# A change to a kernel

A Trainium2 kernel in raw Bass. Each change is traced through the code before it is run; then its result is given, and at the end why.

## The inputs

From the reference program:

~~~python
D_MODEL = 1024
BATCH = 1
SEQ = 512
DEPTH = 2
HEAD_DIM = 64
NSA_HEADS = 16
NSA_GROUPS = 2
NSA_HPG = NSA_HEADS // NSA_GROUPS
NSA_WIDTH = NSA_HEADS * HEAD_DIM
CMP_BLOCK = 32
CMP_STRIDE = 16
CMP_HIDDEN = 2 * HEAD_DIM
SEL_BLOCK = 64
SEL_TOPK = 8
WINDOW = 512
SEL_Q_BLOCK = 64
FOX_HEADS = 16
FOX_WIDTH = FOX_HEADS * HEAD_DIM
Q_BLOCK = 128
ROPE_THETA = 10000.0
RMS_EPS = 1e-6
NEG_INF = -1e30
FORCED_SCORE = 1e4
SPLITS = (
    NSA_WIDTH,
    3 * 2 * NSA_GROUPS * HEAD_DIM,
    3 * NSA_HEADS,
    NSA_WIDTH,
    FOX_WIDTH,
    FOX_WIDTH,
    FOX_WIDTH,
    FOX_HEADS,
    FOX_WIDTH,
    2 * D_MODEL,
)
IN_COLS = sum(SPLITS)
kernel_name = 'nsa_fox_gated_hybrid'
_drawn_inputs = setup_inputs
def setup_inputs(seed: int = 0) -> dict:
    key = jax.random.key(seed)
    ks = jax.random.split(key, 14)
    f32 = jnp.float32
    def nrm(k, shape, scale):
        return jax.random.normal(k, shape, f32) * scale
    return {
        'x': nrm(ks[0], (BATCH, SEQ, D_MODEL), 1.0),
        'norm_g': 1.0 + nrm(ks[1], (DEPTH, D_MODEL), 0.01),
        'w_in': nrm(ks[2], (DEPTH, D_MODEL, IN_COLS), D_MODEL ** -0.5),
        'b_forget': jax.random.uniform(ks[3], (DEPTH, FOX_HEADS), f32, 1.0, 5.0),
        'cmp_pe_k': nrm(ks[4], (DEPTH, CMP_BLOCK, HEAD_DIM), 0.1),
        'cmp_w1_k': nrm(ks[5], (DEPTH, CMP_BLOCK * HEAD_DIM, CMP_HIDDEN), (CMP_BLOCK * HEAD_DIM) ** -0.5),
        'cmp_w2_k': nrm(ks[6], (DEPTH, CMP_HIDDEN, HEAD_DIM), CMP_HIDDEN ** -0.5),
        'cmp_pe_v': nrm(ks[7], (DEPTH, CMP_BLOCK, HEAD_DIM), 0.1),
        'cmp_w1_v': nrm(ks[8], (DEPTH, CMP_BLOCK * HEAD_DIM, CMP_HIDDEN), (CMP_BLOCK * HEAD_DIM) ** -0.5),
        'cmp_w2_v': nrm(ks[9], (DEPTH, CMP_HIDDEN, HEAD_DIM), CMP_HIDDEN ** -0.5),
        'w_proj_nsa': nrm(ks[10], (DEPTH, NSA_WIDTH, D_MODEL), NSA_WIDTH ** -0.5),
        'w_proj_fox': nrm(ks[11], (DEPTH, FOX_WIDTH, D_MODEL), FOX_WIDTH ** -0.5),
        'w_out': nrm(ks[12], (DEPTH, D_MODEL, D_MODEL), D_MODEL ** -0.5),
        'final_g': 1.0 + nrm(ks[13], (D_MODEL,), 0.01),
    }
def setup_inputs(seed=0):
    import zlib
    import numpy as np
    out = dict(_drawn_inputs(seed))
    spreads = {}
    factors = {'norm_g': 8.0,
     'cmp_pe_k': 8.0,
     'cmp_w1_k': 2.826,
     'cmp_w2_k': 2.778,
     'cmp_pe_v': 4.951,
     'final_g': 5.485}
    for name, (base, spread) in spreads.items():
        noise = np.random.default_rng([zlib.crc32(name.encode()), seed]).standard_normal(out[name].shape)
        drawn = base * np.exp(spread * noise) if base else spread * noise
        out[name] = __import__('jax').numpy.asarray(drawn.astype(out[name].dtype))
    for name, factor in factors.items():
        out[name] = (out[name] * factor).astype(out[name].dtype)
    return out
~~~

## The kernel

This version passes the check below. Parts that the changes do not touch are left out, as marked.

~~~python
from contextlib import ExitStack
import numpy as np
import concourse.bass as bass
from concourse import mybir
F32 = mybir.dt.float32
F32R = mybir.dt.float32r
ALU = mybir.AluOpType
ACT = mybir.ActivationFunctionType
AX_X = mybir.AxisListType.X
P = 128
T = 512
D = 1024
DEPTH = 2
HD = 64
HEADS = 16
PAIRS = HEADS // 2
GROUPS = 2
KT = D // P
QT = T // P
CMP_BLOCK, CMP_STRIDE = 32, 16
N_CMP = (T - CMP_BLOCK) // CMP_STRIDE + 1
N_PAD = 32
# ... lines 23 to 28 left out
C_QA = 0
C_KV = C_QA + D
C_G = C_KV + 3 * 2 * GROUPS * HD
C_ZA = C_G + 3 * HEADS
C_QB = C_ZA + D
C_KB = C_QB + D
C_VB = C_KB + D
C_F = C_VB + D
C_ZB = C_F + HEADS
C_RA = C_ZB + D
C_RB = C_RA + D
# ... lines 40 to 46 stand in the diff
SM_RING = 4
CB_PARTS = 10
C_PLACE = 2 * CJ * P + 2 * HD + GROUPS * T + 2 * CJ * GROUPS * N_PAD + 4 * GROUPS * N_PAD
# ... lines 50 to 55 stand in the diff
    while sum(max(0.0, level - b) for b in busy) < total:
        level += 0.05
    cum, done = [], 0.0
    for b in busy:
        done += max(0.0, level - b)
        cum.append(min(total, int(done)))
    cum[-1] = total
    return cum
# ... lines 64 to 67 left out
class Plan:
    def __init__(self, last=False):
        self.last = last
        self.slots = CYCLE_STEPS + (LAG_PV if last else 0)
        busy = [0.0] * self.slots
        for s in range(self.slots):
            for lags, cost in (((-1,), self.score_cost), (both(s, LAG_TURN), self.turn_cost),
                               (both(s, LAG_PV), self.value_cost)):
                for lag in lags:
                    if not last or s - lag < CYCLE_STEPS:
# ... lines 78 to 86 stand in the diff
    @staticmethod
    def score_cost(n):
        if n < 2 * len(NSA_ORDER) and NSA_ORDER[n % 8][1] == 0:
            return SCORE_COST[NSA_ORDER[n % 8]]
        return (1.0, 1.0, 1.5, 2.0)[NSA_ORDER[n % 8][1] if n < 16 else n % QT]
    @staticmethod
    def turn_cost(n):
        return (0.5, 1.0, 1.5, 2.0)[NSA_ORDER[n % 8][1] if n < 16 else n % QT]
    @staticmethod
    def value_cost(n):
        return 5.6 if (n % 8 in (4, 7) if n < 16 else n % QT == QT - 1) else 0.0
class Cycle:
    def __init__(self, l, i, g, first=False, last=False, next_g=None):
# ... lines 100 to 109 stand in the diff
        if s < 16:
            return self.nsa, s
        if s < CYCLE_STEPS:
            return self.fox, s - 16
        return None if self.last else (Pair(True, self.l, self.i + 1, self.next_g), s - CYCLE_STEPS)
class Pair:
    def __init__(self, nsa, l, i, group):
        self.nsa, self.l, self.i, self.g = nsa, l, i, group
# ... lines 118 to 123 left out
    def at(self, s):
        if not self.nsa:
            return divmod(s, QT)
        a, qt = NSA_ORDER[s % 8]
        return 2 * (s // 8) + a, qt
# ... lines 129 to 143 left out
def bass_trunk(nc, x, norm_g, w_in, b_forget, pe_k, w1_k, w2_k, pe_v, w1_v, w2_v, w_nsa, w_fox,
               w_out, final_g, rope_c, rope_s, out):
    ctx = ExitStack()
    with ctx:
        scope = [ctx]
        def sb(name, shape, dt=F32):
            return scope[-1].enter_context(nc.sbuf_tensor(name, shape, dt))
        def psum(name, shape):
            return ctx.enter_context(nc.psum_tensor(name, shape, F32))
        def sem(name):
            return ctx.enter_context(nc.semaphore(name))
# ... lines 155 to 158 left out
        squared, rstd_t = norm_small[:, 0:QT], norm_small[:, QT:2 * QT]
# ... lines 160 to 166 left out
        u_hi = sb("u_hi", [P, KT, T], F32R)
        u_lo = sb("u_lo", [P, KT, T], F32R)
        rstd = sb("rstd", [P, T])
        w_raw = sb("w_raw", [P, 2, KT, P])
        w_hi = sb("w_hi", [P, 2, KT, P], F32R)
        w_lo = sb("w_lo", [P, 2, KT, P], F32R)
# ... lines 173 to 176 left out
        ident = sb("ident", [P, P])
# ... lines 178 to 180 left out
        v_raw = sb("v_raw", [P, T])
        vcb = sb("vcb", [P, GROUPS, 2, P], F32R)
        with ExitStack() as own_place:
            scope.append(own_place)
            y_all = [sb(f"y_all{n}", [P, PAIRS, T]) for n in range(2)]
# ... lines 186 to 191 stand in the diff
        with ExitStack() as own_place:
            scope.append(own_place)
# ... lines 194 to 205 left out
        with ExitStack() as own_place:
            scope.append(own_place)
            xT = sb("xT", [P, KT, T])
            scope.pop()
        with ExitStack() as own:
# ... lines 211 to 217 stand in the diff
            kf_hi = sb("kf_hi", [P, 2, T], F32R)
# ... lines 219 to 224 left out
            z_silu = sb("z_silu", [P, 2, T])
# ... lines 226 to 270 left out
        acc = [psum(f"acc{n}", [P, T]) for n in range(2)]
        scores = [psum(f"scores{n}", [P, T]) for n in range(2)]
        turned = [psum(f"turned{n}", [P, T]) for n in range(2)]
        o_pair = psum("o_pair", [P, T])
        misc = psum("misc", [P, T])
# ... lines 276 to 294 left out
        X_DVE, X_ACT = KT // 2, KT // 2
        x_saved = sem("x_saved")
        x_back = sem("x_back")
        w_landed = [sem(f"w_landed{n}") for n in range(2)]
        w_hi_done = sem("w_hi_done")
        w_lo_done = sem("w_lo_done")
        unit_mm = sem("unit_mm")
# ... lines 302 to 313 left out
        raw_done = sem("raw_done")
# ... lines 315 to 319 left out
        v_raw_done = sem("v_raw_done")
# ... lines 321 to 326 stand in the diff
        c_blk_done = sem("c_blk_done")
# ... lines 328 to 330 left out
        c_out_mm = sem("c_out_mm")
        cb_ready = sem("cb_ready")
# ... lines 333 to 336 left out
        g_turned = sem("g_turned")
        gates_done = sem("gates_done")
        f_step = sem("f_step")
        f_exp = sem("f_exp")
        f_saved = sem("f_saved")
# ... lines 342 to 361 left out
        z_raw_done = sem("z_raw_done")
# ... lines 363 to 387 left out
        w_view = w_in.rearrange("l (k p) c -> p l k c", p=P)
# ... lines 389 to 393 left out
        F_ROWS, F_OWN = slice(GF // 2, GF), slice(3 * HEADS, GF)
        def apart(eng):
# ... lines 396 to 413 stand in the diff
            return kf_hi[:, stream], kf_lo[:, stream]
# ... lines 415 to 438 left out
        def turned_tiles(s, qt):
            bank = turned[s % 2][:, 0:P * (qt + 1)]
# ... lines 441 to 443 left out
        def _(sp):
            def load(src, l, col, width, half, par, free=None):
                sp.wait_ge(w_lo_done, 2 * half + par + 1 if free is None else free)
# ... lines 447 to 452 stand in the diff
                                 w1.rearrange("l (j p) h -> p l j h", p=P)[:, bass.ds(l, 1), j]
                                 ).then_inc(c_landed[a], 16)
            def load_second(l, a, w2):
                sp.dma_start(c_w2[:, a:a + 1, :],
                             w2.rearrange("l h d -> h l d")[:, bass.ds(l, 1)]).then_inc(c_landed[a], 16)
            for n in range(4):
                if n == 1:
                    load(w_view, 0, *KV_UNITS[0], 0, 0)
                cols = slice(D // 4 * n, D // 4 * n + D // 4)
                sp.dma_start(x_nat[:, :, cols], x[0].rearrange("(i p) d -> p i d", p=P)[:, :, cols]
                             ).then_inc(x_landed[n], 16)
            for l in range(DEPTH):
                base = l * (U_ALL // 2)
                def kv(n, **more):
                    if (l, n) != (0, 0):
                        load(w_view, l, *KV_UNITS[n], base + n // 2, n % 2, **more)
                kv(0)
                kv(1)
                for to, n in ((gf_raw[:, :, 0:3 * HEADS], 2), (gf_raw[:, :, 3 * HEADS:GF], 3)):
                    col, width = KV_UNITS[n]
# ... lines 473 to 477 left out
                kv(5, free=2 * base + 4)
# ... lines 479 to 499 stand in the diff
                with sp.Fori(1, KT) as e:
# ... lines 501 to 521 left out
        def _(pool):
# ... lines 523 to 612 left out
            def body(cycle):
                plan, l, i = cycle.plan, cycle.l, cycle.i
                todo = {}
                def at(slot, what):
                    todo.setdefault(slot, []).append(what)
                at(0, lambda: bias_of(cycle.fox))
                at(2, lambda: compressed_shift(cycle.nsa.m))
                at(4, lambda: compressed_scale(cycle.nsa.m, i))
                if not cycle.first:
                    at(10, lambda: gate_output(Pair(False, l, i - 1, cycle.g)))
                at(CYCLE_STEPS + 1 if cycle.last else 16 + LAG_PV + 3, lambda: gate_output(cycle.nsa))
                if cycle.last:
                    at(CYCLE_STEPS + LAG_PV, lambda: gate_output(cycle.fox))
                else:
                    at(plan.end[2] + 4, lambda: q_sin(l * 10 + 3 + i))
                    at(plan.end[2] + 5, lambda: q_sum(l * 10 + 3 + i))
                for s in range(max([plan.slots] + [k + 1 for k in todo])):
                    if s < plan.slots and s - LAG_SCALE < CYCLE_STEPS and cycle.step(s - LAG_SCALE):
                        scale_step(*cycle.step(s - LAG_SCALE))
                    for what in todo.get(s, []):
                        what()
            for l in range(DEPTH):
# ... lines 635 to 659 left out
                apart(pool)
                pool.dma_start(f_dram[:, 0, :], f_hi[F_OWN, :]).then_inc(f_saved, 16)
# ... lines 662 to 668 stand in the diff
        @block.scalar
        def _(act):
            elsewhere = [0]
            def split_hi(half, par, width=P, wait=True):
                act.wait_ge(w_landed[par], 16 * (half + 1 - elsewhere[0]))
                if wait:
                    act.wait_ge(unit_mm, 2 * half + par - 1)
                act.activation(w_hi[:, par, :, 0:width], w_raw[:, par, :, 0:width],
                               ACT.Copy).then_inc(w_hi_done, 1)
# ... lines 678 to 734 left out
            def v_round(n, to):
                act.wait_ge(v_turned, n + 1)
                act.activation(to, misc[:, :].rearrange("p (k s d) -> p s k d", k=QT, s=2),
                               ACT.Copy).then_inc(v_hi_done, 1)
            def z_tanh_of(r, b):
                act.wait_ge(z_raw_done, r + 2)
                act.wait_ge(z_done, r + 1)
                act.activation(z_th[:, :], z_silu[:, b, :], ACT.Tanh, scale=0.5).then_inc(z_th_done, 1)
            def gate_tanh(l, e, par):
                act.wait_ge(m_raw_done, 2 * (KT * l + e) + par + 1)
                act.activation(m_th[:, e % 2, par, :], m_th[:, e % 2, par, :], ACT.Tanh, scale=0.5)\
                    .then_inc(m_th_done, 1)
            def body(cycle):
                plan, l, i, nsa, fox = cycle.plan, cycle.l, cycle.i, cycle.nsa, cycle.fox
                todo = {}
                def at(slot, what):
                    todo.setdefault(slot, []).append(what)
# ... lines 752 to 764 left out
                if not cycle.last:
                    for lag, what in ((2, lambda: swap_copy(c, (0, 1))),
                                      (3, lambda: swap_copy(c, (2, 3))),
# ... lines 768 to 778 stand in the diff
                    act.wait_ge(s_max, t + 1)
# ... lines 780 to 797 left out
                at(16 + LAG_PV + 1, lambda: lower_half(nsa, 1))
# ... lines 799 to 805 stand in the diff
                def cmp_exponent():
                    act.wait_ge(cmp_pool, 3 * m + 1)
                    act.activation(pc[:, :, :], pc[:, :, :], ACT.Exp, scale=SCALE).then_inc(cmp_exp, 1)
# ... lines 809 to 866 left out
            for l in range(DEPTH):
                half0 = l * (U_ALL // 2)
                def kv(n):
                    return half0 + n // 2, n % 2
# ... lines 871 to 908 left out
                act.activation(f_hi[F_ROWS, :], f_b[F_ROWS, :], ACT.Copy).then_inc(f_exp, 1)
                compression_tanh(1)
                swap_copy(l * 10 + 2, (0, 1), src=qk_raw)
                split_hi(*kv(8))
                swap_copy(l * 10 + 2, (2, 3), src=qk_raw)
# ... lines 914 to 923 stand in the diff
                        act.activation(yt_hi[mixer][:, k:k + 2, :], y_all[mixer][:, k:k + 2, :],
                                       ACT.Copy).then_inc(yt_hi_done, 1)
# ... lines 926 to 1020 left out
        def _(dve):
            def split_lo(half, par, width=P):
                dve.wait_ge(w_hi_done, 2 * half + par + 1)
                dve.tensor_tensor(w_lo[:, par, :, 0:width], w_raw[:, par, :, 0:width],
                                  w_hi[:, par, :, 0:width], ALU.subtract).then_inc(w_lo_done, 1)
# ... lines 1026 to 1060 left out
            def v_of(half, par, to, waits):
                dve.wait_ge(unit_mm, 2 * half + par + 1)
                for s, value in waits:
                    dve.wait_ge(s, value)
                scaled(to, acc[par][:, :]).then_inc(v_raw_done, 1)
            def z_raw_of(half, par, r, b):
                dve.wait_ge(unit_mm, 2 * half + par + 1)
                dve.wait_ge(y_mul, r + 1)
                scaled(z_silu[:, b, :], acc[par][:, :]).then_inc(z_raw_done, 1)
            def gate_of(half, l, e, par):
                dve.wait_ge(unit_mm, 2 * half + par + 1)
                scaled(m_th[:, e % 2, par, :], acc[par][:, :]).then_inc(m_raw_done, 1)
# ... lines 1073 to 1108 left out
            def v_rest(n, to, hi):
                dve.wait_ge(v_hi_done, n + 1)
                dve.tensor_tensor(to, misc[:, :].rearrange("p (k s d) -> p s k d", k=QT, s=2), hi,
                                  ALU.subtract).then_inc(v_lo_done, 1)
            def z_silu_of(r, b):
                dve.wait_ge(z_th_done, r + 1)
                dve.scalar_tensor_tensor(z_silu[:, b, :], z_th[:, :], 1.0, z_silu[:, b, :],
                                         ALU.add, ALU.mult).then_inc(z_done, 1)
            def body(cycle):
                plan, l, i, nsa, fox = cycle.plan, cycle.l, cycle.i, cycle.nsa, cycle.fox
                todo = {}
                def at(slot, what):
# ... lines 1121 to 1128 stand in the diff
                def qk_of(n):
                    half, par = cycle.unit(n)
                    dve.wait_ge(unit_mm, 2 * half + par + 1)
# ... lines 1132 to 1144 left out
                if not cycle.last:
                    c = l * 10 + 3 + i
# ... lines 1147 to 1161 stand in the diff
                    bank, first = pair.score_place(s)
# ... lines 1163 to 1205 left out
                def cmp_rest():
                    dve.wait_ge(cmp_pt_hi, m + 1)
                    for odd in range(2):
# ... lines 1209 to 1234 stand in the diff
                        now = s < plan.slots and s - lag < CYCLE_STEPS
                        return cycle.step(s - lag) if now else None
# ... lines 1237 to 1280 left out
            for l in range(DEPTH):
                half0 = l * (U_ALL // 2)
                def kv(n):
                    return half0 + n // 2, n % 2
# ... lines 1285 to 1337 left out
                dve.tensor_tensor_scan(f_b[F_ROWS, :], ones[F_ROWS, 0:1].broadcast_to([GF // 2, T]), f_a[F_ROWS, :], 0.0,
                                       ALU.mult, ALU.add).then_inc(f_step, 1)
                dve.wait_ge(f_step, 6 * l + 4)
                dve.tensor_scalar(f_b[F_ROWS, :], f_b[F_ROWS, :], -1.0 / SCALE, None, ALU.mult).then_inc(f_step, 1)
                split_lo(*kv(7))
# ... lines 1343 to 1348 stand in the diff
                hidden(0)
                raw_of(*kv(6), l * 10 + 2, [], to=qk_raw)
# ... lines 1351 to 1360 left out
                dve.wait_ge(c_out_mm, 2 * l + 1)
                ck = scores[0][0:HD, 0:GROUPS * N_PAD].rearrange("d (g n) -> d g n", g=GROUPS)
# ... lines 1363 to 1373 stand in the diff
                        dve.wait_ge(yt_hi_done, KT * l + KT // 2 * mixer + k // 2 + 1)
                        dve.tensor_tensor(yt_lo[mixer][:, k:k + 2, :], y_all[mixer][:, k:k + 2, :],
                                          yt_hi[mixer][:, k:k + 2, :], ALU.subtract).then_inc(yt_lo_done, 1)
                def part(half, e, n):
# ... lines 1378 to 1491 left out
        def _(pe):
# ... lines 1493 to 1500 left out
            def unit_piece(first, last, half, par, width=P, hi=None, lo=None, each_k=None, free=None, bank=None,
                           late_lo=False, place=None):
                for n in range(first, last):
# ... lines 1504 to 1521 left out
                    if n == 23:
                        ins.then_inc(unit_mm, 1)
            def bank_read(cycle, u):
# ... lines 1525 to 1538 stand in the diff
                    ins = pe.transpose(misc[:, P * kt:P * kt + P], src[:, P * kt:P * kt + P], ident[:, :])
                ins.then_inc(v_turned, 1)
# ... lines 1541 to 1550 stand in the diff
                    n, cols = key_cols(qt), slice(P * qt, P * qt + P)
                    bank, first = pair.score_place(s)
# ... lines 1553 to 1555 left out
                    if s == 0 and 0 in parts:
# ... lines 1557 to 1562 stand in the diff
                        to = scores[bank][:, 0:2 * P].rearrange("p (s c) -> p s c", s=2)
                        k_hi, k_lo = kk_hi[:, pair.g, :, 0:P], kk_lo[:, pair.g, :, 0:P]
                    else:
                        to = scores[bank][:, 0:n]
# ... lines 1567 to 1571 left out
                    if 1 in parts:
                        pe.matmul(to, q_with, k_lo, start=False, stop=True).then_inc(s_mm, 2 if both else 1)
                def turn_step(pair, s, scored=None, ended=None):
                    qt = pair.at(s)[1]
                    if scored:
                        score_step(*scored, parts=(0,))
# ... lines 1578 to 1583 stand in the diff
                        ins = pe.transpose(turned[s % 2][:, P * kt:P * kt + P],
                                           prob[:, s % SM_RING, P * kt:P * kt + P], ident[:, :])
# ... lines 1586 to 1591 left out
                def value_step(pair, a):
                    h, stream, _ = pair.atts()[a]
                    per_head = pair.steps // QT // 2
                    first, last = a % per_head == 0, a % per_head == per_head - 1
                    pe.wait_ge(pt_lo_done, pair.s0 + pair.steps_to(a))
                    if first:
# ... lines 1598 to 1615 stand in the diff
                        ins.then_inc(pv_mm, 1)
# ... lines 1617 to 1623 stand in the diff
                                        kcb[:, nsa.g, :], start=True, stop=True)
# ... lines 1625 to 1717 left out
            ins.then_inc(unit_mm, 1)
            pe.wait_ge(consts, N_CONSTS)
            for l in range(DEPTH):
# ... lines 1721 to 1727 stand in the diff
                    pe.wait_ge(c_blk_done, 2 * l + a + 1)
# ... lines 1729 to 1753 left out
                pe.wait_ge(c_landed[0], 48 * (l + 1))
                hidden(0)
                pe.wait_ge(g_th_done, l + 1)
                apart(pe)
                for i in range(QT):
# ... lines 1759 to 1764 stand in the diff
                kv(7)
                pe.wait_ge(c_hid_done, 2 * l + 1)
                pe.wait_ge(raw_done, l * 10 + 1)
                pe.matmul(scores[0][0:HD, 0:64], c_w2[:, 0, :], c_hid[:, 0, :], start=True,
                          stop=True).then_inc(c_out_mm, 1)
                pe.wait_ge(c_hid_done, 2 * l + 2)
                for g in range(GROUPS):
                    ins = pe.matmul(o_pair[0:N_PAD, HD * g:HD * g + HD], c_hid[:, 1, N_PAD * g:N_PAD * g + N_PAD],
                                    c_w2[:, 1, :], start=True, stop=True)
# ... lines 1774 to 1786 stand in the diff
                for n in range(2):
# ... lines 1788 to 1859 left out
def kernel(**inputs):
# ... lines 1861 to 1864 left out
    for name in _INS:
        a = np.ascontiguousarray(inputs[name])
        arrays[f"in_{name}_dram"] = a
        args.append(nc.dram_tensor(f"in_{name}_dram", a.shape, mybir.dt.from_np(a.dtype), kind="ExternalInput").ap())
    for name, a in zip(("rope_cos", "rope_sin"), rope_tables()):
        arrays[f"in_{name}_dram"] = a
        args.append(nc.dram_tensor(f"in_{name}_dram", a.shape, mybir.dt.from_np(a.dtype), kind="ExternalInput").ap())
    args.append(nc.dram_tensor("out_0_dram", (1, T, D), F32, kind="ExternalOutput").ap())
# ... lines 1873 to 1875 left out
~~~

## The check

Each version is built for the chip and then run in the instruction-level simulator with its race detector on. The run must end, and the outputs must be finite and agree with the reference within bounds. A version can fail by a data race, a semaphore race, a deadlock, NaN or inf, wrong values, a read of memory that it has not written, or a refusal by the build. The simulator fills memory that was never written with NaN and refuses most reads of bytes that still belong to an earlier tile.

## Change 1, to the kernel above

~~~diff
--- before.py
+++ after.py
@@ -40,7 +40,9 @@
 IN_COLS = C_RB + D
 KV_UNITS = [(C_KV, P), (C_KV + P, P), (C_G, 3 * HEADS), (C_F, HEADS),
             (C_KV + 2 * P, P), (C_QA, P), (C_KV + 4 * P, P), (C_KV + 3 * P, P), (C_KV + 5 * P, P), (C_ZA, P)]
-U_CYCLE, U_MERGE, U_OUT, U_ALL = 10, 56, 88, 96
+U_VALUES, U_CYCLE, U_MERGE, U_OUT, U_ALL = 9, 18, 56, 88, 96
+V_CHUNKS = 4
+CYCLE_UNITS = 5
 CYCLE_STEPS = 24
 S_ALL = CYCLE_STEPS * PAIRS
 A_ALL = 6 * PAIRS
@@ -50,6 +52,7 @@
 GAINS, PLACES = (DEPTH + 1) * KT, 2 * DEPTH * CJ
 LAG_SCALE, LAG_TURN, LAG_PT, LAG_PV = 1, 2, 3, 4
 LAG_NARROW = LAG_PV + 2
+KEY_SLOT = 9
 PT_COLS = 3 * 384 + T
 def spread(total, busy):
     level = 0.0
@@ -78,9 +81,11 @@
                         busy[s] += cost((s - lag) % CYCLE_STEPS)
         for s, cost in ((1, 2.0), (5, 2.0), (10, 1.0), (18, 1.0)):
             busy[s] += cost
-        self.cum = spread(24 * 6, busy)
+        if last:
+            busy = [b if s < KEY_SLOT else b + 2.5 for s, b in enumerate(busy)]
+        self.cum = spread(24 * CYCLE_UNITS, busy)
         self.begin, self.end = {}, []
-        for u in range(6):
+        for u in range(CYCLE_UNITS):
             first = next(s for s in range(self.slots) if self.cum[s] > 24 * u)
             self.begin.setdefault(first, []).append(u)
             self.end.append(next(s for s in range(self.slots) if self.cum[s] >= 24 * u + 24))
@@ -100,10 +105,10 @@
         self.l, self.i, self.g, self.first, self.last = l, i, g, first, last
         self.next_g = g if next_g is None else next_g
         self.plan = Plan(last)
-        self.half = l * (U_ALL // 2) + U_CYCLE // 2 + 3 * i
+        self.first_unit = l * U_ALL + U_CYCLE + CYCLE_UNITS * i
         self.nsa, self.fox = Pair(True, l, i, g), Pair(False, l, i, g)
     def unit(self, u):
-        return self.half + u // 2, u % 2
+        return divmod(self.first_unit + u, 2)
     def step(self, s):
         if s < 0:
             return None if self.first else (Pair(False, self.l, self.i - 1, self.g), 8 + s)
@@ -186,6 +191,10 @@
             scope.pop()
         with ExitStack() as own_place:
             scope.append(own_place)
+            v_all = sb("v_all", [P, 2, PAIRS, T], F32R)
+            scope.pop()
+        with ExitStack() as own_place:
+            scope.append(own_place)
             m_hi = sb("m_hi", [P, KT, T], F32R)
             m_lo = sb("m_lo", [P, KT, T], F32R)
             scope.pop()
@@ -211,7 +220,7 @@
             scope.append(own)
             v_pair = sb("v_pair", [P, 2, 2, QT, 2 * HD], F32R)
             o_low = sb("o_low", [HD, 2, T])
-            v_fox = sb("v_fox", [P, 2, QT, 2 * HD], F32R)
+            v_last = sb("v_last", [P, 2, T], F32R)
             pt_hi = sb("pt_hi", [P, 2, PT_COLS], F32R)
             pt_lo = sb("pt_lo", [P, 2, PT_COLS], F32R)
             prob = sb("prob", [P, SM_RING, T])
@@ -321,6 +330,11 @@
         v_turned = sem("v_turned")
         v_hi_done = sem("v_hi_done")
         v_lo_done = sem("v_lo_done")
+        vf_mm = sem("vf_mm")
+        vf_hi_done = sem("vf_hi_done")
+        vf_lo_done = sem("vf_lo_done")
+        rstd_turned = sem("rstd_turned")
+        rstd_column = sem("rstd_column")
         c_landed = [sem("c_k_landed"), sem("c_v_landed")]
         c_raw_done = sem("c_raw_done")
         c_src_done = sem("c_src_done")
@@ -396,18 +410,22 @@
             eng.nop(nofuse=True)
         def key_cols(qt):
             return P * (qt + 1)
-        def cycles(eng, l, body, unrolled=False):
-            body(Cycle(l, 0, 0, first=True))
-            if unrolled:
-                for i in range(1, PAIRS - 1):
-                    body(Cycle(l, i, i // (PAIRS // GROUPS)))
-            else:
-                with eng.Fori(1, PAIRS // GROUPS - 1) as i:
-                    body(Cycle(l, i, 0))
-                body(Cycle(l, PAIRS // GROUPS - 1, 0, next_g=1))
-                with eng.Fori(PAIRS // GROUPS, PAIRS - 1) as i:
-                    body(Cycle(l, i, 1))
-            body(Cycle(l, PAIRS - 1, 1, last=True))
+        def cycles(l, body):
+            for i in range(PAIRS):
+                body(Cycle(l, i, i // (PAIRS // GROUPS), first=i == 0, last=i == PAIRS - 1,
+                           next_g=min(i + 1, PAIRS - 1) // (PAIRS // GROUPS)))
+        def fox_values(i, stream, kt):
+            cols = slice(2 * HD * kt, 2 * HD * kt + 2 * HD)
+            return v_last[:, stream, cols] if i == PAIRS - 1 else v_all[:, stream, i + 1, cols]
+        def values_banks(half):
+            return (turned[0], turned[1], scores[1], scores[0]) if half == 0 else (acc[0], misc, o_pair, turned[0])
+        def values_parts(half, t):
+            first = 2 * HD * t
+            bank = values_banks(half)[t][:, :].rearrange("p (i h c) -> p h i c", i=V_CHUNKS, h=2)
+            if half == 0:
+                return [(bank, v_all[:, :, 1:1 + V_CHUNKS, first:first + 2 * HD])]
+            return [(bank[:, :, 0:V_CHUNKS - 1], v_all[:, :, 1 + V_CHUNKS:PAIRS, first:first + 2 * HD]),
+                    (bank[:, :, V_CHUNKS - 1], v_last[:, :, first:first + 2 * HD])]
         def keys(pair, stream):
             if pair.nsa:
                 return kk_hi[:, pair.g, stream], kk_lo[:, pair.g, stream]
@@ -447,6 +465,12 @@
                 apart(sp)
                 sp.dma_start(w_raw[:, par:par + 1, :, 0:width],
                              src[:, bass.ds(l, 1), :, bass.ds(col, width)]).then_inc(w_landed[par], 16)
+            def load_values(l, n, half, par):
+                ks, col = slice(2 * (n % V_CHUNKS), 2 * (n % V_CHUNKS) + 2), C_VB + T * (n // V_CHUNKS)
+                sp.wait_ge(w_lo_done, 2 * half + par + 1)
+                apart(sp)
+                sp.dma_start(w_raw[:, par, :, :].rearrange("p (k j) c -> p k (j c)", k=2).unsqueeze(1),
+                             w_view[:, bass.ds(l, 1), ks, bass.ds(col, T)]).then_inc(w_landed[par], 16)
             def load_hidden(l, a, w1):
                 for j in (slice(0, CJ // 2), slice(CJ // 2, CJ)):
                     sp.dma_start(c_w1[:, a:a + 1, j, :],
@@ -479,21 +503,17 @@
                 kv(6)
                 load_hidden(l, 1, w1_v)
                 load_second(l, 1, w2_v)
-                for n in range(7, len(KV_UNITS)):
-                    kv(n)
-                with sp.Fori(0, PAIRS - 1) as i:
-                    half = base + U_CYCLE // 2 + 3 * i
-                    load(w_view, l, C_QB + P * i, P, half, 0)
-                    load(w_view, l, C_KB + P * i, P, half, 1)
-                    load(w_view, l, C_QA + P + P * i, P, half + 1, 0)
-                    load(w_view, l, C_VB + P * i, P, half + 1, 1)
-                    load(w_view, l, C_ZB + P * i, P, half + 2, 0)
-                    load(w_view, l, C_ZA + P + P * i, P, half + 2, 1)
-                half, last = base + U_CYCLE // 2 + 3 * (PAIRS - 1), P * (PAIRS - 1)
-                load(w_view, l, C_QB + last, P, half, 0)
-                load(w_view, l, C_KB + last, P, half, 1)
-                load(w_view, l, C_VB + last, P, half + 1, 0)
-                load(w_view, l, C_ZB + last, P, half + 1, 1)
+                kv(7)
+                kv(8)
+                for n in range(2 * V_CHUNKS):
+                    load_values(l, n, *divmod(l * U_ALL + U_VALUES + n, 2))
+                load(w_view, l, *KV_UNITS[U_VALUES], *divmod(l * U_ALL + U_CYCLE - 1, 2))
+                for i in range(PAIRS):
+                    own_cols = [C_QB + P * i, C_KB + P * i, C_QA + P + P * i, C_ZB + P * i, C_ZA + P + P * i]
+                    if i == PAIRS - 1:
+                        own_cols = [C_QB + P * i, C_KB + P * i, C_ZB + P * i]
+                    for u, col in enumerate(own_cols):
+                        load(w_view, l, col, P, *divmod(l * U_ALL + U_CYCLE + CYCLE_UNITS * i + u, 2))
                 merge0 = base + U_MERGE // 2
                 load(w_view, l, C_RA, P, merge0, 0)
                 load(w_view, l, C_RB, P, merge0, 1)
@@ -662,7 +682,7 @@
                 pool.dma_start(f_dram[:, 1, :], f_lo[F_OWN, :]).then_inc(f_saved, 16)
                 pool.wait_ge(f_saved, 32 * (l + 1))
                 apart(pool)
-                cycles(pool, l, body, unrolled=True)
+                cycles(l, body)
                 pool.wait_ge(y_mul, 2 * PAIRS * (l + 1) + 2)
                 apart(pool)
                 pool.dma_start(xT[:, :, :], x_dram).then_inc(x_back, 16)
@@ -768,11 +788,10 @@
                                       (6, lambda: q_round((0,), [(rope_done, c + 1), (s_mm, fox.s0 + 1)])),
                                       (7, lambda: q_round((1,), []))):
                         at(plan.end[2] + lag, what)
-                v, z = (2, 3) if cycle.last else (3, 4)
-                at(plan.end[v] + 3, lambda: v_round(l * 10 + 2 + i, v_fox[:, :, :, 0:HD]))
+                z = 2 if cycle.last else 3
                 at(plan.end[z] + 2, lambda: z_tanh_of(fox.r, 1))
                 if not cycle.first:
-                    at(max(0, Plan().end[5] + 1 - CYCLE_STEPS) + 1, lambda: z_tanh_of(nsa.r, 0))
+                    at(max(0, Plan().end[4] + 1 - CYCLE_STEPS) + 1, lambda: z_tanh_of(nsa.r, 0))
                 def exp_step(pair, s):
                     t = pair.s0 + s
                     ring, width = s % SM_RING, P * (pair.at(s)[1] + 1)
@@ -799,7 +818,7 @@
                 if cycle.last:
                     at(CYCLE_STEPS + 1, lambda: lower_half(fox, 0))
                     at(CYCLE_STEPS + LAG_PV, lambda: lower_half(fox, 1))
-                    at(plan.end[4] + 3, lambda: gate_tanh(l, 0, 0))
+                    at(plan.end[3] + 3, lambda: gate_tanh(l, 0, 0))
                 if cycle.first:
                     at(1, lambda: z_tanh_of(2 * PAIRS * l, 0))
                 m = nsa.m
@@ -914,10 +933,34 @@
                 split_hi(*kv(9))
                 k_round(q_rope, [(0, 1), (1, 1)], [(rope_done, l * 10 + 3)])
                 split_hi(*kv(10))
+                def values_high(half, t):
+                    if t < QT - 1:
+                        act.wait_ge(vf_mm, (QT - 1) * (2 * l + half) + t + 1)
+                    else:
+                        act.wait_ge(unit_mm, l * U_ALL + U_VALUES + V_CHUNKS * (half + 1))
+                    for src, to in values_parts(half, t):
+                        ins = act.activation(to[..., 0:HD], src, ACT.Copy, scale=rstd_t[:, t:t + 1])
+                    ins.then_inc(vf_hi_done, 1)
                 act.wait_ge(x_saved, 16 * (l + 1))
-                v_round(l * 10, v_pair[:, :, 0, :, 0:HD])
-                v_round(l * 10 + 1, v_pair[:, :, 1, :, 0:HD])
-                cycles(act, l, body)
+                v_round(2 * l, v_pair[:, :, 0, :, 0:HD])
+                split_hi(*kv(11))
+                v_round(2 * l + 1, v_pair[:, :, 1, :, 0:HD])
+                split_hi(*kv(12))
+                split_hi(*kv(13))
+                act.wait_ge(f_saved, 32 * (l + 1))
+                if l:
+                    act.wait_ge(rstd_column, l)
+                values_high(0, 0)
+                split_hi(*kv(14))
+                for t in range(1, QT):
+                    values_high(0, t)
+                for n in (15, 16, 17):
+                    split_hi(*kv(n))
+                for t in range(QT - 1):
+                    values_high(1, t)
+                split_hi(*kv(18))
+                values_high(1, QT - 1)
+                cycles(l, body)
                 merge0 = half0 + U_MERGE // 2
                 def yt_high(mixer, pieces):
                     for k in pieces:
@@ -1121,8 +1164,7 @@
                     todo.setdefault(slot, []).append(what)
                 parts = l * 26 + 3 + 3 * i
                 qk = 2 * (l * PAIRS + i)
-                v, z = (2, 3) if cycle.last else (3, 4)
-                at(plan.end[v] + 1, lambda: v_of(*cycle.unit(v), v_raw[:, :], [(v_turned, l * 10 + 2 + i)]))
+                z = 2 if cycle.last else 3
                 for slot, units in plan.begin.items():
                     for u in units:
                         at(slot + 1, lambda u=u: split_lo(*cycle.unit(u + 1)))
@@ -1147,15 +1189,14 @@
                     at(plan.end[2] + 1, lambda: raw_of(*cycle.unit(2), c, [(rope_done, c), (cmp_s, nsa.m + 1)]))
                     at(plan.end[2] + 2, lambda: q_cos(l * 10 + 3 + i))
                     at(plan.end[2] + 8, lambda: q_rest(parts + 2))
-                at(plan.end[v] + 4, lambda: v_rest(l * 10 + 2 + i, v_fox[:, :, :, HD:2 * HD], v_fox[:, :, :, 0:HD]))
                 at(plan.end[z] + 1, lambda: z_raw_of(*cycle.unit(z), fox.r, 1))
                 at(plan.end[z] + 3, lambda: z_silu_of(fox.r, 1))
                 if not cycle.first:
-                    late = max(0, Plan().end[5] + 1 - CYCLE_STEPS)
-                    at(late, lambda: z_raw_of(cycle.half - 1, 1, nsa.r, 0))
+                    late = max(0, Plan().end[4] + 1 - CYCLE_STEPS)
+                    at(late, lambda: z_raw_of(*cycle.unit(-1), nsa.r, 0))
                     at(late + 2, lambda: z_silu_of(nsa.r, 0))
                 if cycle.last:
-                    at(plan.end[4] + 1, lambda: gate_of(*cycle.unit(4)[:1], l, 0, 0))
+                    at(plan.end[3] + 1, lambda: gate_of(*cycle.unit(3)[:1], l, 0, 0))
                 def max_step(pair, s):
                     t, qt, ring = pair.s0 + s, pair.at(s)[1], s % SM_RING
                     width = P * (qt + 1)
@@ -1209,26 +1250,10 @@
                         ins = dve.tensor_tensor(every_other(own(1), odd), turned_pc(odd), every_other(own(0), odd),
                                                 ALU.subtract)
                     ins.then_inc(cmp_pt_lo, 1)
-                cv = o_pair[0:N_PAD, 0:GROUPS * HD].rearrange("n (g d) -> n g d", g=GROUPS)
-                def vcb_upper(places):
-                    dve.wait_ge(c_out_mm, 2 * l + 2)
-                    for n in places:
-                        dve.tensor_scalar(vcb[N_PAD * n:N_PAD * n + N_PAD, :, n % 2, 0:HD], cv, 0.5, None,
-                                          ALU.mult).then_inc(cb_ready, 1)
-                def vcb_lower(places):
-                    dve.wait_ge(cb_ready, CB_PARTS * l + 6)
-                    for n in places:
-                        dve.scalar_tensor_tensor(vcb[N_PAD * n:N_PAD * n + N_PAD, :, n % 2, HD:2 * HD], cv, 0.5,
-                                                 vcb[0:N_PAD, :, 0, 0:HD], ALU.mult, ALU.subtract).then_inc(cb_ready, 1)
                 at(2, cmp_top)
                 at(4, cmp_norm)
                 at(8 if cycle.last else 7, cmp_rest)
                 if cycle.first:
-                    at(3, lambda: vcb_upper((0, 1)))
-                    at(4, lambda: vcb_upper((2, 3)))
-                    at(5, lambda: vcb_lower((0, 1)))
-                    at(6, lambda: vcb_lower((2, 3)))
-                    at(0, lambda: v_rest(l * 10 + 1, v_pair[:, :, 1, :, HD:2 * HD], v_pair[:, :, 1, :, 0:HD]))
                     at(3, lambda: z_silu_of(2 * PAIRS * l, 0))
                 for s in range(max([plan.slots] + [k + 1 for k in todo])):
                     def step(lag):
@@ -1343,6 +1368,10 @@
                 dve.wait_ge(g_turned, l + 1)
                 dve.tensor_scalar(gates[:, :, :], misc[:, 0:QT * 3 * HEADS].rearrange("p (q c) -> p q c", q=QT),
                                   0.5, 0.5, ALU.mult, ALU.add).then_inc(gates_done, 1)
+                if l:
+                    dve.wait_ge(rstd_turned, l)
+                    dve.tensor_copy(rstd_t, misc[:, 2 * P:3 * P].rearrange("p (q c) -> p q c", q=QT)[:, :, 0]
+                                    ).then_inc(rstd_column, 1)
                 dve.wait_ge(gates_done, 2 * l + 1)
                 dve.tensor_scalar(gates[:, 0, 0:HEADS], gates[:, 0, 0:HEADS], past_first[:, 0:1], None,
                                   ALU.mult).then_inc(gates_done, 1)
@@ -1363,11 +1392,47 @@
                 for h in range(2):
                     dve.tensor_scalar(kcb[own(h), :, N_PAD * h:N_PAD * h + N_PAD], ck, 0.5, None,
                                       ALU.mult).then_inc(cb_ready, 1)
-                v_rest(l * 10, v_pair[:, :, 0, :, HD:2 * HD], v_pair[:, :, 0, :, 0:HD])
                 k_rest(q_rope, [(0, 1), (1, 1)], l * 26 + 2)
                 split_lo(*kv(10))
-                z_raw_of(*kv(9), 2 * PAIRS * l, 0)
-                cycles(dve, l, body)
+                v_rest(2 * l, v_pair[:, :, 0, :, HD:2 * HD], v_pair[:, :, 0, :, 0:HD])
+                cv = o_pair[0:N_PAD, 0:GROUPS * HD].rearrange("n (g d) -> n g d", g=GROUPS)
+                def vcb_upper(places):
+                    dve.wait_ge(c_out_mm, 2 * l + 2)
+                    for n in places:
+                        dve.tensor_scalar(vcb[N_PAD * n:N_PAD * n + N_PAD, :, n % 2, 0:HD], cv, 0.5, None,
+                                          ALU.mult).then_inc(cb_ready, 1)
+                def vcb_lower(places):
+                    dve.wait_ge(cb_ready, CB_PARTS * l + 6)
+                    for n in places:
+                        dve.scalar_tensor_tensor(vcb[N_PAD * n:N_PAD * n + N_PAD, :, n % 2, HD:2 * HD], cv, 0.5,
+                                                 vcb[0:N_PAD, :, 0, 0:HD], ALU.mult, ALU.subtract).then_inc(cb_ready, 1)
+                def values_low(half, t):
+                    dve.wait_ge(vf_hi_done, 2 * QT * l + QT * half + t + 1)
+                    whole, *rest = values_parts(half, t)
+                    by_head = [(whole[0][:, h], whole[1][:, h]) for h in range(2)]
+                    for src, to in by_head + rest:
+                        ins = dve.scalar_tensor_tensor(to[..., HD:2 * HD], src, rstd_t[:, t:t + 1], to[..., 0:HD],
+                                                       ALU.mult, ALU.subtract)
+                    ins.then_inc(vf_lo_done, 1)
+                vcb_upper((0, 1, 2, 3))
+                split_lo(*kv(11))
+                vcb_lower((0, 1, 2, 3))
+                v_rest(2 * l + 1, v_pair[:, :, 1, :, HD:2 * HD], v_pair[:, :, 1, :, 0:HD])
+                split_lo(*kv(12))
+                split_lo(*kv(13))
+                dve.wait_ge(f_saved, 32 * (l + 1))
+                values_low(0, 0)
+                split_lo(*kv(14))
+                for t in range(1, QT):
+                    values_low(0, t)
+                for n in (15, 16, 17):
+                    split_lo(*kv(n))
+                for t in range(QT - 1):
+                    values_low(1, t)
+                split_lo(*kv(18))
+                values_low(1, QT - 1)
+                z_raw_of(*kv(17), 2 * PAIRS * l, 0)
+                cycles(l, body)
                 merge0 = half0 + U_MERGE // 2
                 def yt_low(mixer, pieces):
                     for k in pieces:
@@ -1525,14 +1590,12 @@
                 l, i = cycle.l, cycle.i
                 r = cycle.nsa.r
                 if u == 0:
-                    return (v_raw_done, l * 10 + 2) if cycle.first else (z_raw_done, r + 1)
+                    return (vf_lo_done, 2 * QT * l + QT + 1) if cycle.first else (z_raw_done, r + 1)
                 if u == 1:
                     return z_raw_done, r + 2
                 if u in (2, 3):
                     return qk_raw_done, 2 * (l * PAIRS + i) + u - 1
-                if u == 4:
-                    return (v_raw_done, l * 10 + 3 + i) if cycle.last else (raw_done, l * 10 + 4 + i)
-                return (z_raw_done, r + 3) if cycle.last else (v_raw_done, l * 10 + 3 + i)
+                return (z_raw_done, r + 3) if cycle.last else (raw_done, l * 10 + 4 + i)
             def turn_v(n, src):
                 pe.wait_ge(v_raw_done, n + 1)
                 for kt in range(QT):
@@ -1541,10 +1604,6 @@
             def body(cycle):
                 plan, l, i, nsa, fox = cycle.plan, cycle.l, cycle.i, cycle.nsa, cycle.fox
                 extra = {}
-                def turn():
-                    pe.wait_ge(v_lo_done, l * 10 + 2 + i)
-                    turn_v(l * 10 + 2 + i, v_raw)
-                extra.setdefault(plan.end[2 if cycle.last else 3] + 2, []).append(turn)
                 def score_step(pair, s, parts=(0, 1)):
                     a, qt = pair.at(s)
                     h, stream, branch = pair.atts()[a]
@@ -1557,6 +1616,8 @@
                         pe.wait_ge(part_lo_done, l * 26 + 3 * pair.i + (3 if pair.nsa else 5))
                         if not pair.nsa:
                             pe.wait_ge(f_landed, 32 * (pair.m + 1))
+                    if s == 0 and cycle.first and pair is nsa:
+                        pe.wait_ge(vf_lo_done, 2 * QT * l + QT)
                     if 0 in parts and not (cycle.first and pair is nsa and s < 2):
                         pe.wait_ge(s_max, pair.s0 + s - (2 if pair.nsa and s % 8 == 3 else 1))
                     if both:
@@ -1578,6 +1639,8 @@
                     if ended:
                         value_narrow(*ended, 0)
                     pe.wait_ge(s_scaled, pair.s0 + s + 1)
+                    if cycle.first and pair is nsa and s == 0:
+                        pe.wait_ge(vf_lo_done, 2 * QT * (l + 1))
                     if not (cycle.first and pair is nsa and s < 2):
                         pe.wait_ge(pt_lo_done, pair.s0 + s - 1)
                     for kt in range(qt + 1):
@@ -1598,18 +1661,18 @@
                         pe.wait_ge(o_read, 2 * pair.r + h + 1)
                     if cycle.first and pair is nsa and a == 0:
                         pe.wait_ge(cb_ready, CB_PARTS * (l + 1))
-                    if a == 0:
-                        pe.wait_ge(v_lo_done, l * 10 + 2 + (0 if pair.nsa else pair.i + 1))
+                    if a == 0 and pair.nsa:
+                        pe.wait_ge(v_lo_done, 2 * l + 2)
                     for kt in range(QT - 1):
                         q0 = P * kt
-                        v = v_pair[:, pair.g, stream, kt, :] if pair.nsa else v_fox[:, stream, kt, :]
+                        v = v_pair[:, pair.g, stream, kt, :] if pair.nsa else fox_values(pair.i, stream, kt)
                         for m, pt in enumerate((pt_hi, pt_lo)):
                             pe.matmul(o_pair[:, q0:T], v, pt[:, a % 2, 384 * kt + q0:384 * kt + T],
                                       start=first and (kt, m) == (0, 0), stop=False)
                 def value_narrow(pair, a, m):
                     h, stream, _ = pair.atts()[a]
                     per_head, kt = pair.steps // QT // 2, QT - 1
-                    v = v_pair[:, pair.g, stream, kt, :] if pair.nsa else v_fox[:, stream, kt, :]
+                    v = v_pair[:, pair.g, stream, kt, :] if pair.nsa else fox_values(pair.i, stream, kt)
                     ins = pe.matmul(o_pair[:, P * kt:T], v, (pt_hi, pt_lo)[m][:, a % 2, 384 * kt + P * kt:384 * kt + T],
                                     start=False, stop=m == 1 and a % per_head == per_head - 1)
                     if m:
@@ -1617,7 +1680,8 @@
                 def cmp_scores():
                     pe.wait_ge(raw_done, l * 10 + 3 + i)
                     pe.wait_ge(cb_ready, CB_PARTS * l + 2)
-                    pe.wait_ge(v_lo_done, l * 10 + 2 + i)
+                    if cycle.first:
+                        pe.wait_ge(vf_lo_done, 2 * QT * (l + 1))
                     apart(pe)
                     for qt in range(QT):
                         ins = pe.matmul(misc[:, 64 * qt:64 * qt + 64], q_raw[:, P * qt:P * qt + P],
@@ -1721,7 +1785,7 @@
                 half0 = l * (U_ALL // 2)
                 readers = [(x_done, X_DVE + KT * l - 1) if l else None, (x_done, X_DVE + KT * l) if l else None, None, None,
                            None if l else (x_done, X_DVE), (c_raw_done, 2 * l + 2), (c_raw_done, 2 * l + 1),
-                           (raw_done, l * 10 + 2), (raw_done, l * 10 + 3), (v_raw_done, l * 10 + 1)]
+                           (raw_done, l * 10 + 2), (raw_done, l * 10 + 3)]
                 def kv(n, **more):
                     unit_piece(0, 24, half0 + n // 2, n % 2, kv_widths[n], free=readers[n], **more)
                 def hidden(a):
@@ -1759,6 +1823,11 @@
                     ins = pe.transpose(misc[:, 48 * i:48 * i + 48], g_th[:, P * i:P * i + P],
                                        ident[0:3 * HEADS, 0:3 * HEADS])
                 ins.then_inc(g_turned, 1)
+                if l:
+                    for qt in range(QT):
+                        ins = pe.transpose(misc[:, 2 * P + 32 * qt:2 * P + 32 * qt + 32], rstd[0:32, P * qt:P * qt + P],
+                                           ident[0:32, 0:32])
+                    ins.then_inc(rstd_turned, 1)
                 kv(6)
                 pe.wait_ge(c_landed[1], 48 * (l + 1))
                 hidden(1)
@@ -1774,13 +1843,43 @@
                 ins.then_inc(c_out_mm, 1)
                 kv(8)
                 pe.wait_ge(gates_done, 2 * l + 1)
-                turn_v(l * 10, z_silu[:, 0, :])
-                kv(9)
-                pe.wait_ge(v_lo_done, l * 10 + 1)
-                turn_v(l * 10 + 1, z_silu[:, 1, :])
+                if l:
+                    pe.wait_ge(rstd_column, l)
+                turn_v(2 * l, z_silu[:, 0, :])
+                def values(n):
+                    part, c = divmod(n, V_CHUNKS)
+                    unit = l * U_ALL + U_VALUES + n
+                    par = unit % 2
+                    w_of = [w[:, par, :, :].rearrange("p (k j) c -> p k (j c)", k=2) for w in (w_hi, w_lo)]
+                    pe.wait_ge(w_lo_done, unit + 3)
+                    for t in range(QT):
+                        bank, cols = values_banks(part)[t], slice(P * t, P * t + P)
+                        if n == V_CHUNKS and t == 1:
+                            pe.wait_ge(v_lo_done, 2 * l + 2)
+                        if n == V_CHUNKS and t == 2:
+                            pe.wait_ge(cb_ready, CB_PARTS * (l + 1))
+                        if n == V_CHUNKS and t == 3:
+                            pe.wait_ge(vf_lo_done, 2 * QT * l + 1)
+                        if n == 0 and t == 3:
+                            pe.wait_ge(cb_ready, CB_PARTS * l + 2)
+                        for j in range(2):
+                            for m, (u, w) in enumerate(((u_hi, 0), (u_lo, 0), (u_hi, 1))):
+                                ins = pe.matmul(bank[:, :], u[:, 2 * c + j, cols], w_of[w][:, j, :],
+                                                start=(c, j, m) == (0, 0, 0), stop=(c, j, m) == (V_CHUNKS - 1, 1, 2))
+                        if t == QT - 1:
+                            ins.then_inc(unit_mm, 1)
+                        elif c == V_CHUNKS - 1:
+                            ins.then_inc(vf_mm, 1)
+                values(0)
+                values(1)
+                pe.wait_ge(v_lo_done, 2 * l + 1)
+                turn_v(2 * l + 1, z_silu[:, 1, :])
+                for n in range(2, 2 * V_CHUNKS):
+                    values(n)
+                unit_piece(0, 24, *divmod(l * U_ALL + U_CYCLE - 1, 2), free=(v_raw_done, 2 * l + 1))
                 pe.wait_ge(pads, 2 + 5 * l + 3)
                 apart(pe)
-                cycles(pe, l, body)
+                cycles(l, body)
                 merge0, base = half0 + U_MERGE // 2, 2 * KT * l
                 def projected(half, mixer, free, each_k=None):
                     unit_piece(0, 24, half, mixer, hi=yt_hi[mixer], lo=yt_lo[mixer], each_k=each_k, free=free)
~~~

### Trace

1. Hunks in diff order.
 - Constants: `U_VALUES` 9, `U_CYCLE` 18, `CYCLE_UNITS` 5, `KEY_SLOT`.
 - `Plan`: five units, extra cost in the last cycle.
 - `Cycle.unit`: flat unit numbers.
 - SBUF: `v_all` in an `own_place`; `v_last` replaces `v_fox`.
 - Semaphores: `vf_mm`, `vf_hi_done`, `vf_lo_done`, `rstd_turned`, `rstd_column`.
 - `cycles` unrolled; new `fox_values`, `values_banks`, `values_parts`.
 - SP: `load_values`, new load order.
 - ACT: `values_high`, fewer `v_round`.
 - DVE: `values_low`, `vcb_*` moved ahead of the cycles, `rstd_t` copied for l=1.
 - PE: `bank_read`, new waits, `rstd` transposes into `misc`, `values`, `turn_v` indices.

2. Unit numbering. Value units are 9..16, ZA is 17, cycle 0 starts at 18, cycle 7 at 18+35=53. The last cycle loads 53, 54, 55, then the merge starts at 56 = `U_MERGE`. The last cycle still runs five units, so u=3 and u=4 are 56 and 57. `gate_of(*cycle.unit(3)[:1], l, 0, 0)` gets half 28, par 0, which is 56. Splits: preamble through `kv(18)`, cycle 0 splits 19..23, cycle 7 splits 54..58. Contiguous.

3. Is `pe.wait_ge(w_lo_done, unit + 3)` off by two? `load` waits for unit+1 before unit's own load, and unit 0 waits for 1 before any split. Two increments therefore precede the splits, and unit k's low part is count k+3. `load_values` waits for unit+1, the low part of unit-2, last reader of that `w_raw` half. Right.

4. Shapes. `w_raw[:, par]` viewed "p (k j) c -> p k (j c)" is [128,2,512]; the source has k rows 2c, 2c+1 and 512 columns. The matmul takes `u[:, 2 * c + j, cols]` with weight row j, so 4 units × 2 rows cover KT=8. Output is [128 tokens, 512], one bank. `start` is true only at (0,0,0), so each bank holds one group. The bank view [P,h,i,c] is [128,2,4,64]; `v_all[:, :, 1:5, ...][..., 0:HD]` is [128,2,4,64]. Half 1 gives three pairs to slots 5..7 and the fourth to `v_last`. `fox_values(i)` reads slot i+1 or `v_last` for i=7. Consistent. `values_low` has one PSUM tensor, one SBUF tensor and a [P,1] scalar, with two free dimensions, legal under the one-PSUM-input rule the Trainium skill gives for VectorE. ACT reads PSUM with a [P,1] scale, a form the skill's ScalarE page allows.

5. Counts. `vf_mm` gains three per half (t<3 at c=3), matching `(QT - 1) * (2 * l + half) + t + 1`. t=3 waits for `unit_mm` 9+4=13, unit 12 done, and 17, unit 16 done. `vf_hi_done` and `vf_lo_done` gain 8 per layer.

6. Banks in `values`. Half 0: scores[0] at t=3 waits for `cb_ready` 10l+2, the two `kcb` reads of `ck`. Half 1: acc[0] was last read by unit 8's `v_of`; `turn_v(2 * l + 1)` waits for `v_raw_done` 2l+2 earlier in PE order. misc waits for `v_lo_done` 2l+2. o_pair waits for `cb_ready` 10(l+1): two `kcb`, four upper, four lower. turned[0] waits for `vf_lo_done` 8l+1, which is `values_low(0, 0)`. Unit 17 in acc[1] waits for unit 7's read.

7. First cycle banks. u=0 in acc[0] waits for 8l+5, `values_low(1, 0)`. Score s=0 waits for 8l+4, half 0 complete. Turn s=0 and `cmp_scores` wait for 8(l+1), so turned, misc and o_pair are free. In later cycles u=0 needs the previous ZB: `z_raw_done` r+1; u=1 the previous ZA: r+2. u=4 needs unit 2's reader, `raw_done` l*10+4+i, or r+3 for the last cycle's ZB. Each names the unit two earlier.

8. Deadlock by hand, l=0. ACT splits 9 and 10, then `v_round(0)` needs the turn PE issues after unit 8. Split 11 needs unit 9; `values(0)` needs low 9 and `cb_ready` 2, both earlier on DVE. PE then waits for `v_lo_done` 1, which DVE's `v_rest` gives before split 11. Split 13 needs unit 11; PE runs it after low 11. `values_high(0,0)` needs unit 12, t=0. Unit 13 at t=3 needs `values_low(0,0)`, which DVE does before `split_lo(*kv(14))`. Splits 15 to 17 need units 13 to 15; 18 needs 16. `z_raw_of(*kv(17))` needs unit 17, run by PE before the cycles. No circle.

9. Does `v_all` collide with `y_all`, which appears to share its bytes? Both are 32 KiB. v_all[:, s, j] is 2 KiB at 16 KiB·s + 2 KiB·j, the same place as y_all[s][:, j]. Fox pair i uses slot i+1, and cycle i writes only output column i. Cycle 0 writes column 0, which holds no values. Cycle 1 writes column 1 after fox 0's o_pair results have been taken, since the single o_pair must be drained first and `gate_output` of fox 0 comes at slot 10. A middle trip, i=4, keeps the same gap. The f buffers in that place are guarded by `f_saved` on ACT and DVE. Buffers in the left-out place of lines 194 to 205 cannot be checked in full, but PE reads issued before the values have completed by `vf_mm`.

10. SBUF: `v_last` is 2·512·4 = 4096 bytes, equal to `v_fox`. `v_all` needs 32 KiB, no more than `m_hi` plus `m_lo` or `y_all`.

11. `rstd_t` in layer 1. PE transposes rstd[0:32] into misc columns 256..383; DVE takes column 0 of each 32. ACT waits for `rstd_column`, and DVE reaches it through `vf_hi_done`. `turn_v(2 * l)` waits for it before overwriting misc. PE's read of `rstd` follows `g_th_done`, whose inputs were presumably scaled by `rstd`. Layer 0's `rstd_t` writer is in left-out lines, though the name predates the change.

12. Same place: `ins.then_inc(g_turned, 1)` is followed by four more writes of bank misc, while DVE may read misc columns 0..191 for `gates`. Nothing orders these. The bytes are disjoint (192 < 256), so no value is at risk by address, but the Trainium skill's PSUM page warns that PE writing and DVE reading one bank and quadrant collide even at different columns. DVE also has `split_lo(*kv(7))` ahead of its wait, and the four writes are only 32 columns wide, so actual overlap depends on timing. This stays open, in layer 1 only.

13. Could the last cycle's z block? `z_raw_of(fox.r)` at `end[2]+1` needs the y product of fox 6, which Pool makes at slot 10. The extra 2.5 from slot 9 loads about two units into slots 0..8, so unit 2 ends some slots after 10 on a rough estimate. `SCORE_COST` is left out; the margin looks adequate.

14. Weighing. Counts, banks, shapes and order agree throughout. The riskiest new access is PE's `rstd` write in misc beside the `gates` read; byte ranges are disjoint and `rstd_column` plus `gates_done` close the later reuse, leaving a possible bank conflict that is not certain on every schedule. `v_all` over `y_all` is closed by the i+1 slot. The forecast is a pass, with the bank conflict as the main alternative.

Verdict before the run: it passes the check (chance of passing: 68 in 100).

### Result

The version failed with a data race.

~~~text
PsumBankConflict: PSUM bank conflict (core 0): DVE READ(misc) and the earlier PE WRITE(misc) both use PSUM bank 7, partitions 0-31, and nothing orders them: the earlier instruction is PE instruction #3785 and engine DVE is only synchronized with PE instructions through #3781.
Prior Instruction I-14805 :  PE Matmult out=[dt.float32@misc_set+352:[[512, 128], [1, 32]]] in=[dt.float32@ident_set:[[128, 32], [1, 32]], dt.float32@rstd_set+384:[[512, 32], [1, 128]]] start_tensor_calc=True stop_tensor_calc=True is_transpose=True tile_size=(32, 128) tile_position=(0, 0)  update:S[rstd_turned]++1
Current Instruction I-8091 : DVE TensorScalarPtr wait:S[g_turned]>=2 out=[dt.float32@gates_set:[[192, 128], [1, 192]]] in=[dt.float32@misc_set:[[512, 128], [1, 192]], 0.5, 0.5] op0=AluOpType.mult reverse0=False op1=AluOpType.add reverse1=False apply_transpose=False is_tensor_scalar_addr=False is_scalar_tensor_tensor=False is_tensor_tensor_scan=False negate_second_output=False  update:S[gates_done]++1
~~~

## Trying a fix

Step 12 found this fault: the `rstd` transposes that follow `g_turned` are PE's #3785, `misc` +352 being the last one's columns. The `gates` read, I-8091, waits only for `g_turned` >= 2. It must also wait for `rstd_turned`, so that wait moves above the read.

~~~diff
--- before.py
+++ after.py
@@ -1367,8 +1367,9 @@
                 split_lo(*kv(7))
                 dve.wait_ge(g_turned, l + 1)
+                if l:
+                    dve.wait_ge(rstd_turned, l)
                 dve.tensor_scalar(gates[:, :, :], misc[:, 0:QT * 3 * HEADS].rearrange("p (q c) -> p q c", q=QT),
                                   0.5, 0.5, ALU.mult, ALU.add).then_inc(gates_done, 1)
                 if l:
-                    dve.wait_ge(rstd_turned, l)
                     dve.tensor_copy(rstd_t, misc[:, 2 * P:3 * P].rearrange("p (q c) -> p q c", q=QT)[:, :, 0]
                                     ).then_inc(rstd_column, 1)
~~~

In layer 1 the `gates` read now starts only after the fourth `rstd` transpose, whose increment also follows the other three in PE order. PE waits for nothing between `g_turned` and `rstd_turned`, so no circle arises, and no count changes. The copy into `rstd_t` follows on the same engine with its data already there. The risk left is a second fault later in layer 1 or in left-out places that share bytes with `v_all`. Chance of passing: 77 in 100.

The patched version passed the check.

The run confirms that waiting for `rstd_turned` before the `gates` read closes the reported pair and that no further fault shows in the simulator; the patched version was not run on a chip. The patch cures the fault and keeps the whole change. The overlap it removes, of that read with PE's four `rstd` transposes in layer 1, is the fault itself. #3785 in the message is only the last of those four, which are PE's #3782 to #3785. PE could instead issue those transposes before the `g_th` ones, so that `g_turned` covers both.

## Why change 1 failed

The deciding rule is in the message and in the Trainium skill's page "PSUM — Partial Sum Buffer": accesses by two engines to one bank and quadrant must be ordered, whatever the columns.

Before the change, the `g_th` transpose that raises `g_turned` was PE's last write to `misc` ahead of the `gates` read, and `pe.wait_ge(gates_done, 2 * l + 1)` held back the next `turn_v`.

A chip can be harmed: the page measures `PSUM_COLLISION` and wrong read data where a PE write overlaps a VectorE read. Whether they overlap depends on when DVE arrives.

The trace in hindsight. Step 12 reached the right pair, "Nothing orders these", and cited the page's warning, then left it "open" because "actual overlap depends on timing". It assumed, without checking, that an unordered pair needs actual overlap to fail. The check runs a race detector, and the result reports this unordered bank pair as a fault, so lack of order was enough.

Step 14 then said that "order" agrees "throughout", which step 12 had already contradicted. Its remark that `rstd_column` plus `gates_done` "close the later reuse" is true, but they order only PE's later reuse of `misc` in `turn_v(2 * l)`, not the earlier pair. Calling the conflict "not certain on every schedule" repeats the assumption of step 12, and "byte ranges are disjoint" defends addresses, which the bank rule ignores.

Step 13 ended on an estimate. The patched version keeps that plan of slots and passes, so no block shows there, though the margin claimed is not measured.

Step 9's sentence that "cycle i writes only output column i" is false as it stands: after the first cycle, the Pool body also runs `gate_output(Pair(False, l, i - 1, cycle.g))` at slot 10, for the fox pair of the cycle before. The body of `gate_output` is left out; if it writes that pair's column i-1, the values there were those of fox pair i-2, already used, so this does no harm.

To carry over. When PE writes are appended to a PSUM bank after the semaphore increment that releases another engine to read that bank, check by bank and quadrant that the reader's wait covers the last write, or that the later writes wait for the read. Disjoint columns do not close it, nor does unlikely overlap.
